# A change to a kernel

A Trainium2 kernel in Tile. Each change is traced through the code before it is run; then its result is given, and at the end why.

## The reference

~~~python
import jax, jax.numpy as jnp
from jax import lax
import numpy as np
D_MODEL = 1024
BATCH = 1
SEQ = 4096
DEPTH = 1
CHUNK = 64
Q_BLOCK = 128
EPS = 1e-6
N_HEADS_A = 8
N_KV_A = 2
HEAD_DIM = 64
ROT_DIM = HEAD_DIM // 4
ROPE_THETA = 500000.0
N_IDX_HEADS = 8
IDX_DIM = 32
IDX_ROT_DIM = IDX_DIM // 4
TOPK_MAX = 256
WIDTH_A = N_HEADS_A * HEAD_DIM
POOL_WINDOWS = (2, 4, 8, 16)
N_POOL_GROUPS = 4
POOL_GROUP_DIM = 128
WIDTH_B = N_POOL_GROUPS * POOL_GROUP_DIM
N_BRANCHES = 2
SPLIT_SIZES = (
    WIDTH_A,
    N_KV_A * HEAD_DIM,
    N_KV_A * HEAD_DIM,
    N_IDX_HEADS * IDX_DIM,
    IDX_DIM,
    N_IDX_HEADS,
    WIDTH_A,
    WIDTH_B,
    WIDTH_B,
    N_BRANCHES * D_MODEL,
)
D_IN = int(sum(SPLIT_SIZES))
SPLIT_POINTS = [int(s) for s in np.cumsum(SPLIT_SIZES)[:-1]]
kernel_name = "hybrid_dsa_pool_gated_block"
def rms_norm(t, g):
    tf = t.astype(jnp.float32)
    tf = tf * lax.rsqrt(jnp.mean(tf * tf, axis=-1, keepdims=True) + EPS)
    return (tf * g.astype(jnp.float32)).astype(t.dtype)
def rope_tables(positions, rot_dim):
    half = rot_dim // 2
    inv_freq = ROPE_THETA ** (-jnp.arange(half, dtype=jnp.float32) / half)
    ang = positions.astype(jnp.float32)[..., None] * inv_freq
    return jnp.cos(ang), jnp.sin(ang)
def apply_partial_rope(t, cos, sin):
    half = cos.shape[-1]
    tf = t.astype(jnp.float32)
    c = cos[:, :, None, :]
    s = sin[:, :, None, :]
    t1 = tf[..., :half]
    t2 = tf[..., half:2 * half]
    out = jnp.concatenate([t1 * c - t2 * s, t1 * s + t2 * c, tf[..., 2 * half:]], axis=-1)
    return out.astype(t.dtype)
def dsa_attention(q, k, v, qi, ki, wi, k_sel):
    B, S = q.shape[0], q.shape[1]
    n_blocks = S // Q_BLOCK
    rep = N_HEADS_A // N_KV_A
    key_chunk = jnp.arange(S) // CHUNK
    scale = HEAD_DIM ** -0.5
    def block(i):
        start = i * Q_BLOCK
        qb = lax.dynamic_slice_in_dim(q, start, Q_BLOCK, axis=1)
        qib = lax.dynamic_slice_in_dim(qi, start, Q_BLOCK, axis=1)
        wib = lax.dynamic_slice_in_dim(wi, start, Q_BLOCK, axis=1)
        q_chunk = (start + jnp.arange(Q_BLOCK)) // CHUNK
        allowed = key_chunk[None, :] <= q_chunk[:, None]
        logits = jnp.einsum('bqhd,bsd->bqhs', qib, ki)
        iscore = jnp.einsum('bqhs,bqh->bqs', jax.nn.relu(logits), wib).astype(jnp.float32)
        iscore = jnp.where(allowed[None], iscore, -jnp.inf)
        _, idx = lax.top_k(iscore, k_sel)
        valid = key_chunk[idx] <= q_chunk[None, :, None]
        kg = jax.vmap(lambda kb, ib: kb[ib])(k, idx)
        vg = jax.vmap(lambda vb, ib: vb[ib])(v, idx)
        qg = qb.reshape(B, Q_BLOCK, N_KV_A, rep, HEAD_DIM)
        s = jnp.einsum('bqgrd,bqkgd->bqgrk', qg, kg).astype(jnp.float32) * scale
        s = jnp.where(valid[:, :, None, None, :], s, -jnp.inf)
        p = jax.nn.softmax(s, axis=-1).astype(v.dtype)
        o = jnp.einsum('bqgrk,bqkgd->bqgrd', p, vg)
        return o.reshape(B, Q_BLOCK, N_HEADS_A * HEAD_DIM)
    out = lax.map(block, jnp.arange(n_blocks))
    return out.transpose(1, 0, 2, 3).reshape(B, S, N_HEADS_A * HEAD_DIM)
def multiscale_pool(u, pool_w, pool_scale):
    B, S = u.shape[0], u.shape[1]
    ug = u.astype(jnp.float32).reshape(B, S, N_POOL_GROUPS, POOL_GROUP_DIM)
    cs = jnp.cumsum(ug, axis=1)
    t = jnp.arange(S)
    outs = []
    for g, w in enumerate(POOL_WINDOWS):
        c = cs[:, :, g]
        lagged = jnp.pad(c, ((0, 0), (w, 0), (0, 0)))[:, :S]
        count = jnp.minimum(t + 1, w).astype(jnp.float32)[None, :, None]
        outs.append((c - lagged) / count - ug[:, :, g])
    pooled = jnp.stack(outs, axis=2).astype(u.dtype)
    mixed = jnp.einsum('bsgc,gcd->bsgd', pooled, pool_w)
    return mixed.reshape(B, S, WIDTH_B) * pool_scale
def setup_inputs(seed: int = 0) -> dict:
    key = jax.random.key(seed)
    ks = jax.random.split(key, 13)
    f32 = jnp.float32
    x = jax.random.normal(ks[0], (BATCH, SEQ, D_MODEL), f32)
    offsets = jax.random.randint(ks[1], (BATCH, 1), 0, 100000, dtype=jnp.int32)
    positions = (jnp.arange(SEQ, dtype=jnp.int32)[None, :] + offsets).astype(jnp.int32)
    norm_g = 1.0 + 0.02 * jax.random.normal(ks[2], (DEPTH, D_MODEL), f32)
    w_in = jax.random.normal(ks[3], (DEPTH, D_MODEL, D_IN), f32) * D_MODEL ** -0.5
    merge_bias = 0.02 * jax.random.normal(ks[4], (DEPTH, N_BRANCHES, D_MODEL), f32)
    q_norm_g = 1.0 + 0.02 * jax.random.normal(ks[5], (DEPTH, HEAD_DIM), f32)
    k_norm_g = 1.0 + 0.02 * jax.random.normal(ks[6], (DEPTH, HEAD_DIM), f32)
    pool_w = jax.random.normal(ks[7], (DEPTH, N_POOL_GROUPS, POOL_GROUP_DIM, POOL_GROUP_DIM), f32) * POOL_GROUP_DIM ** -0.5
    pool_scale = 1.0 + 0.1 * jax.random.normal(ks[8], (DEPTH, WIDTH_B), f32)
    w_branch_a = jax.random.normal(ks[9], (DEPTH, WIDTH_A, D_MODEL), f32) * WIDTH_A ** -0.5
    w_branch_b = jax.random.normal(ks[10], (DEPTH, WIDTH_B, D_MODEL), f32) * WIDTH_B ** -0.5
    w_out = jax.random.normal(ks[11], (DEPTH, D_MODEL, D_MODEL), f32) * D_MODEL ** -0.5
    return {"x": x, "positions": positions, "norm_g": norm_g, "w_in": w_in,
            "merge_bias": merge_bias, "q_norm_g": q_norm_g, "k_norm_g": k_norm_g,
            "pool_w": pool_w, "pool_scale": pool_scale, "w_branch_a": w_branch_a,
            "w_branch_b": w_branch_b, "w_out": w_out}
def reference(x, positions, norm_g, w_in, merge_bias, q_norm_g, k_norm_g, pool_w, pool_scale,
              w_branch_a, w_branch_b, w_out):
    B, S = x.shape[0], x.shape[1]
    k_sel = min(TOPK_MAX, S // 4)
    cos_a, sin_a = rope_tables(positions, ROT_DIM)
    cos_i, sin_i = rope_tables(positions, IDX_ROT_DIM)
    for layer in range(DEPTH):
        h = rms_norm(x, norm_g[layer])
        proj = h @ w_in[layer]
        q, k, v, qi, ki, wi, z_a, u_b, z_b, gates = jnp.split(proj, SPLIT_POINTS, axis=-1)
        q = q.reshape(B, S, N_HEADS_A, HEAD_DIM)
        k = k.reshape(B, S, N_KV_A, HEAD_DIM)
        v = v.reshape(B, S, N_KV_A, HEAD_DIM)
        q = apply_partial_rope(rms_norm(q, q_norm_g[layer]), cos_a, sin_a)
        k = apply_partial_rope(rms_norm(k, k_norm_g[layer]), cos_a, sin_a)
        qi = apply_partial_rope(qi.reshape(B, S, N_IDX_HEADS, IDX_DIM), cos_i, sin_i) * (IDX_DIM ** -0.5)
        ki = apply_partial_rope(ki[:, :, None, :], cos_i, sin_i)[:, :, 0, :]
        wi = wi * (N_IDX_HEADS ** -0.5)
        a = dsa_attention(q, k, v, qi, ki, wi, k_sel) * jax.nn.silu(z_a)
        b = multiscale_pool(u_b, pool_w[layer], pool_scale[layer]) * jax.nn.silu(z_b)
        g = jax.nn.sigmoid(gates.reshape(B, S, N_BRANCHES, D_MODEL) + merge_bias[layer])
        y = g[:, :, 0] * (a @ w_branch_a[layer]) + g[:, :, 1] * (b @ w_branch_b[layer])
        x = x + y @ w_out[layer]
    return x
_drawn_inputs = setup_inputs
def setup_inputs(seed=0):
    import zlib
    import numpy as np
    out = dict(_drawn_inputs(seed))
    spreads = {}
    factors = {'norm_g': 5.536, 'merge_bias': 8.0, 'q_norm_g': 8.0, 'k_norm_g': 8.0}
    for name, (base, spread) in spreads.items():
        noise = np.random.default_rng([zlib.crc32(name.encode()), seed]).standard_normal(out[name].shape)
        drawn = base * np.exp(spread * noise) if base else spread * noise
        out[name] = __import__('jax').numpy.asarray(drawn.astype(out[name].dtype))
    for name, factor in factors.items():
        out[name] = (out[name] * factor).astype(out[name].dtype)
    return out
~~~

## The kernel

This version passes the check below. Parts that the changes do not touch are left out, as marked.

~~~python
import math
from bisect import insort
from contextlib import ExitStack
from heapq import heappop, heappush
from statistics import NormalDist
import numpy as np
import concourse.bass as bass
import concourse.tile as tile
from concourse import mybir
F32 = mybir.dt.float32
F32R = mybir.dt.float32r
BF = mybir.dt.bfloat16
# ... lines 13 to 15 left out
OP = mybir.AluOpType
AX = mybir.AxisListType
PSUM = bass.MemoryType.PSUM
DRAM = bass.MemoryType.DRAM
S, D, P = 4096, 1024, 128
NB = S // P
KT = D // P
CH = 512
NCH = S // CH
EPS = 1e-6
C_Q, C_K, C_V, C_QI, C_KI, C_WI = 0, 512, 640, 768, 1024, 1056
C_ZA, C_U, C_ZB, C_GA, C_GB = 1064, 1576, 2088, 2600, 3624
NROW = 1064
# ... lines 29 to 36 left out
LAT = 0.1
# ... lines 38 to 40 left out
FD = 4
# ... lines 42 to 50 left out
PB = 1
SGB = 4
WR = 2
RL = 4
CHN = 4.0
RING = 9984
T_IN = 10.0
STR = 1.0
# ... lines 59 to 68 stand in the diff
    def __init__(self, ring, make):
        self.ring, self.make, self.users, self.t = ring, make, 0, None
class Step:
    def __init__(self, eng, cost, key, fn, after, use):
        self.eng, self.cost, self.key, self.fn, self.use = eng, cost, key, fn, use
        self.wait, self.then, self.ready = 0, [], 0.0
        for x in after:
            self.wait += 1
            x.then.append(self)
        for x in self.use:
            x.users += 1
class Plan:
    def __init__(self):
        self.room, self.make, self.rings, self.steps = {}, {}, {}, []
    def ring(self, name, bufs, make):
        self.room[name], self.make[name], self.rings[name] = bufs, make, []
    def new(self, name):
        return Tile_(name, self.make[name])
    def have(self, name, t=None):
        x = self.new(name)
        x.t = x.make() if t is None else t
        self.rings[name].append(x)
        return x
    def add(self, eng, cost, key, fn, after=(), new=(), use=()):
        s = Step(eng, cost, key, fn, [x for x in after if x is not None], (*new, *use))
        self.steps.append(s)
        return s
    def run(self, lat):
        ring = self.rings
        ready = {}
        busy = {}
        now, order, done, left = 0.0, 0, [], len(self.steps)
        seq = {id(s): i for i, s in enumerate(self.steps)}
        def push(s):
            insort(ready.setdefault(s.eng, []), (s.key, seq[id(s)], s.ready))
# ... lines 104 to 150 left out
class K:
    def __init__(self, tc, a):
        self.tc, self.nc, self.a = tc, tc.nc, a
        self.es = ExitStack()
        self.cp = self.es.enter_context(tc.tile_pool(name="consts", reuse_waits="tile", bufs=1))
        self.dp = self.es.enter_context(tc.tile_pool(name="scratch", bufs=1, space=DRAM))
    def consts(self):
        nc, cp, a = self.nc, self.cp, self.a
        self.esi = ExitStack()
        ci = self.ci = self.esi.enter_context(self.tc.tile_pool(name="constsi", reuse_waits="tile", bufs=1))
        self.flag = cp.tile([P, NB], F32, name="flag")
        self.es1 = ExitStack()
        c1 = self.es1.enter_context(self.tc.tile_pool(name="consts1", reuse_waits="tile", bufs=1))
# ... lines 164 to 174 left out
    def tables(self, pt):
        nc, a = self.nc, self.a
        with self.tc.tile_pool(name="prep", reuse_waits="tile", bufs=1) as sp:
            rows = sp.tile([28, P], F32, name="rows")
# ... lines 179 to 233 left out
    def mm3(self, out, lh, ll, rh, rl, kt):
        nc = self.nc
        for k in range(kt):
            nc.tensor.matmul(out, lh(k), rh(k), start=(k == 0), stop=False)
            nc.tensor.matmul(out, lh(k), rl(k), start=False, stop=False)
            nc.tensor.matmul(out, ll(k), rh(k), start=False, stop=(k == kt - 1))
    def phase1(self):
# ... lines 241 to 245 left out
        with ExitStack() as es:
            sp = es.enter_context(tc.tile_pool(name="p1", reuse_waits="tile", bufs=2))
            esx = ExitStack()
            xp = esx.enter_context(tc.tile_pool(name="p1x", reuse_waits="tile", bufs=2, side="right"))
            wp = es.enter_context(tc.tile_pool(name="p1w", reuse_waits="tile", bufs=1))
            pp = es.enter_context(tc.tile_pool(name="p1ps", reuse_waits="tile", bufs=2, space=PSUM))
            X, H, M, R, W = {}, {}, {}, {}, {}
            gn = xp.tile([P, D], F32, name="gn", bufs=1)
            def ep():
                esx.close()
                self.esr = ExitStack()
                self.early = self.esr.enter_context(tc.tile_pool(name="a2e", reuse_waits="tile", bufs=2, side="right"))
# ... lines 258 to 282 left out
            def project(t, key, c0=0, c1=None):
                if t not in M:
                    M[t] = (pp.tile([P, 1024], F32, name="ma"), pp.tile([P, 512], F32, name="mb"))
                hh, hl = H[t]
                wh, wl = W[key]
                c1 = c1 or wh.shape[2]
                m, o = {"q": (M[t][0], 0), "kv": (M[t][0], 512), "i": (M[t][1], 0)}[key]
                self.mm3(m[:, o + c0:o + c1], lambda k: hh[:, k], lambda k: hl[:, k], lambda k: wh[:, k, c0:c1],
                         lambda k: wl[:, k, c0:c1], KT)
# ... lines 292 to 335 left out
            def weights(key, c0, w):
# ... lines 337 to 340 left out
                for o in range(0, w, 128):
                    e = min(w, o + 128)
                    raw = xp.tile([P, KT, 128], F32, name="wraw", bufs=WR)
# ... lines 344 to 362 left out
            for f in range(2):
                fs = slice(f * 512, f * 512 + 512)
# ... lines 365 to 417 left out
    def on_early(self, part):
# ... lines 419 to 422 left out
        for c0 in ((C_U, C_ZB), (C_GA, C_GA + P), (C_GA + 2 * P,))[part]:
            raw = self.early.tile([P, KT, P], F32, name="wraw", bufs=2)
# ... lines 425 to 434 left out
    def split(self, pool, src, shape, name, bufs=2):
        nc = self.nc
        h = pool.tile(shape, F32R, name=name + "h", bufs=bufs)
        l = pool.tile(shape, F32R, name=name + "l", bufs=bufs)
        nc.scalar.activation(h, src, AF.Copy)
        nc.vector.tensor_tensor(l, src, h.bitcast(F32), op=OP.subtract)
        return h, l
    def guess(self, pl, new, ring, key):
# ... lines 443 to 458 left out
        m1 = 1 / math.sqrt(2 * math.pi)
        m2 = 0.5 - m1 * m1
        m3 = 2 * m1 - 1.5 * m1 + 2 * m1 ** 3
        pc = new("pd")
        def first():
            v.tensor_reduce(ks, self.qn2[:, :, 8], axis=AX.X, op=OP.add)
            v.memset(ones, 1.0 / (S * 32))
        def powers():
# ... lines 467 to 469 left out
            v.tensor_reduce(mu, a1, axis=AX.X, op=OP.add)
            v.tensor_reduce(sd, a2, axis=AX.X, op=OP.add)
            v.tensor_reduce(sk, a3, axis=AX.X, op=OP.add)
        def rest():
            v.tensor_scalar(sd, sd, 1e-20, None, op0=OP.max)
            v.reciprocal(t, sd)
            for _ in range(3):
# ... lines 477 to 483 left out
            v.scalar_tensor_tensor(self.T0, mu, m1, t, op0=OP.mult, op1=OP.add)
# ... lines 485 to 491 left out
        s = pl.add("act", 1.7, key, lambda: nc.scalar.activation(a1, self.qn2[:, :, 0:8], AF.Sqrt, scale=c), [s])
        s = pl.add("dve", 2.0, key, powers, [s])
        s = pl.add("act", 0.2, key, lambda: nc.scalar.activation(sd, sd, AF.Sqrt, scale=m2), [s])
        return pl.add("dve", 3.5, key, rest, [s])
    def phase_index(self):
        nc, tc, a = self.nc, self.tc, self.a
# ... lines 498 to 504 stand in the diff
        rp = es.enter_context(tc.tile_pool(name="a2r", reuse_waits="tile", bufs=1))
        pp = es.enter_context(tc.tile_pool(name="a2ps", reuse_waits="tile", bufs=1, space=PSUM))
        es.enter_context(tc.manual_schedule())
        pl = Plan()
        new = pl.new
        w2 = 2 * P
        hs = [P, 2, KT, P]
        for pool, rings in (
                (pp, {"ps": (2, [P, 1024], F32), "pd": (3, [P, CH], F32), "pt": (1, [P, 4, P], F32)}),
                (self.early, {"wraw": (2, [P, KT, P], F32), "wgh": (5, [P, KT, P], F32R), "wgl": (5, [P, KT, P], F32R),
                              "h00": (1, hs, F32R), "h10": (1, hs, F32R)}),
                (sp, {"h01": (1, hs, F32R), "h11": (1, hs, F32R), "qi": (2, [P, 296], F32), "q4": (2, [P, 4, 4, 32], F32),
                      "qT": (2, [P, 8, P], F32R), "rl": (RL, [P, 1024], F32), "sg": (1, [P, S], mybir.dt.float8e4),
# ... lines 518 to 525 stand in the diff
        v.memset(self.flag, 0.0)
        self.on_early(2)
        ring = rp.tile([P, RING], F32, name="ring")
        mk = [rp.tile([P, 6, 8], I32, name=f"mk{i}") for i in range(2)]
        groups = [[31], [30], [29], [28], [27], [26], [25], [24], [23], [22], [21], [19, 20],
                  [17, 18], [15, 16], [12, 13, 14], [9, 10, 11], [4, 5, 6, 7, 8], [2, 3]]
        where = {}
        for i, g in enumerate(groups):
            n = sum(P * (b + 1) for b in g)
            o = 0 if i % 2 == 0 else RING - n
            for b in g:
                where[b] = ring[:, o:o + P * (b + 1)]
# ... lines 538 to 549 left out
        for i in range(len(groups) + 1):
            t0.append(t0[-1] + span(i))
        r31 = new("qi")
        rows = slice(S - P, S)
        s0 = pl.add("dma", 0.8, -50, lambda: dma(r31.t, self.rowD[rows, C_QI:NROW]), use=[r31])
        k4, pk = new("q4"), new("pt")
        x31 = rp.tile([P, 9, 32], F32, name="si")
        s1 = pl.add("act", 0.4, -50, lambda: act.activation(
            x31, r31.t[:, 0:288].rearrange("p (h d) -> p h d", d=32), AF.Square), [s0], use=[r31])
        n1 = pl.add("dve", 0.4, -50, lambda: v.tensor_reduce(self.qn2[:, NB - 1], x31, axis=AX.X, op=OP.add), [s1])
        def spread():
            act.activation(k4.t[:, 0], bc(r31.t[:, None, 256:288], [P, 4, 32]), AF.Copy)
            act.activation(self.wi[:, NB - 1], r31.t[:, 288:296], AF.Copy)
        s2 = pl.add("act", 0.4, -50, spread, [s0], use=[r31, k4])
# ... lines 564 to 573 left out
        Q = {}
        def prep(b, key):
            q, t = new("qi"), new("qT")
            ld = pl.add("dma", 0.8, key - 10, lambda: dma(q.t[:, 0:256], self.rowD[b * P:(b + 1) * P, C_QI:C_QI + 256]),
                        use=[q])
            out = []
            for f in range(2):
# ... lines 581 to 585 left out
                def turn(q4=q4, pt=pt):
# ... lines 587 to 594 left out
        def scores(b, key, total, free):
            L = P * (b + 1)
            acc = where[b]
            t, have = Q[b]
            adds = []
            os_ = list(range(0, L, 1024))
            while os_:
                k = 3 if len(os_) == 3 else min(2, len(os_))
                some, os_ = os_[:k], os_[k:]
                prev, base = {}, {}
# ... lines 605 to 609 left out
                for h in range(8):
                    for o in some:
# ... lines 612 to 614 left out
                        def mm(ps=ps, o=o, n=n, h=h):
                            for s in range(0, n, 512):
                                e = min(n, s + 512)
                                pe.matmul(ps.t[:, s:e], t.t[:, h], self.kis[:, o + s:o + e], start=True, stop=True)
# ... lines 619 to 627 left out
        def topk(gi, key, scored):
# ... lines 629 to 632 left out
            tk = new("tk")
            nd, hi, lo, s1, s2 = (mk[gi % 2][:, i, :n] for i in range(5))
# ... lines 635 to 639 left out
            def start():
                T, A, B = one(0), two(1), two(3)
# ... lines 642 to 649 left out
            def update(i):
                T, A, B, cur, dd, z0, ss = one(0), two(1), two(3), two(5), two(7), one(11), one(12)
# ... lines 652 to 690 left out
            for i in range(7):
                ev = []
                for j, b in enumerate(g):
                    L = P * (b + 1)
                    sg = new("sg")
# ... lines 696 to 707 left out
        def finish(b, j, key, sg, tk, evals):
            L = P * (b + 1)
# ... lines 710 to 717 left out
            s0 = pl.add("dve", 0.4, key, begin, evals, use=[tk, v9])
# ... lines 719 to 735 left out
            s1 = pl.add("dve", 1.0, key, choose, pieces, use=[v9, cand, tk, sel, j9])
            out = []
            for p in range(n_p):
# ... lines 739 to 743 left out
                out.append(s)
                pl.add("dma", 1.0, key, lambda bt=bt, o=o, n=n: dma(self.biasD[b, :, o:o + n], bt.t[:, :n]), [s], use=[bt])
            return out
        ends, scored = [], {}
        for i, g in enumerate(groups):
# ... lines 749 to 757 left out
            ends.append(topk(i, t0[i + 1] - TKL, scored))
        self.dense(pl, new, rp)
        pl.run(LAT)
        es.close()
# ... lines 762 to 764 left out
    def dense(self, pl, new, rp):
        nc, a = self.nc, self.a
        v, act, pe, po, dma = nc.vector, nc.scalar, nc.tensor, nc.gpsimd, nc.sync.dma_start
        w_in = a["w_in"][0]
        w2 = 2 * P
        cols = {"u": lambda i: [(C_U + i * P, P)], "zb": lambda i: [(C_ZB + i * P, P)],
                "a": lambda i: [(C_GA + i * P, P)], "b": lambda i: [(C_GB + i * P, P)],
                "za": lambda i: [(C_ZA + i * 64, 64), (C_ZA + 256 + i * 64, 64)]}
        gates = [("a", i) for i in range(8)] + [("b", i) for i in range(8)] + [("za", i) for i in range(4)]
        sweeps = [[("u", g), ("zb", g)] + gates[3 * g:3 * g + 3] for g in range(4)] + [gates[12:16], gates[16:20]]
        halo, wm = [], []
        mr = pl.have("sgm").t.rearrange("p (g c) -> p g c", c=P)
        dma(mr, a["pool_w"][0].rearrange("g p c -> p g c"))
        for g in range(4):
            wm.append(self.split(rp, mr[:, g], [P, P], f"wm{g}", bufs=1))
# ... lines 780 to 786 stand in the diff
            u, sg, zs, x0, x1 = new("u"), new("sgm"), new("zsm"), new("s0"), new("s1")
            k = t - DEV
            def first():
                act.activation(u.t[:, 16:], pu.t[:, :w2], AF.Copy)
                act.activation(sg.t[:, :w2], pz.t[:, :w2], AF.Sigmoid)
            e0 = pl.add("pool", 0.17, k, lambda: po.tensor_copy(u.t[:, 0:16], halo[g]), [chain[g]], use=[u])
            e1 = pl.add("act", 0.62, k, first, done, use=[u, pu, pz, sg])
            def sums():
                po.tensor_copy(halo[g], u.t[:, w2:])
                cur, lo, sh = u.t, 0, 1
                for i in range(g + 1):
                    nx = (x0, x1)[i % 2].t
                    po.tensor_tensor(nx[:, lo + sh:], cur[:, lo + sh:], cur[:, lo:16 + w2 - sh], op=OP.add)
                    cur, lo, sh = nx, lo + sh, sh * 2
                if c == 0:
                    po.tensor_tensor(cur[:, 16:32], cur[:, 16:32], self.cst[:, 32 + 16 * g:48 + 16 * g], op=OP.mult)
            s = chain[g] = pl.add("pool", 0.2 + 0.69 * (g + 1), k, sums, [e0, e1], use=[u, x0] + ([x1] if g else []))
# ... lines 804 to 810 stand in the diff
            s = pl.add("pool", 0.69, k, lambda: po.tensor_tensor(pq.t, cur.t[:, 16:], ph.t.bitcast(F32), op=OP.subtract),
                       [s], use=[cur, ph, pq])
            s = pl.add("pe", 0.33, k, lambda: self.mm3(pm.t[:, :w2], lambda k: wm[g][0], lambda k: wm[g][1],
# ... lines 814 to 826 stand in the diff
            cs = slice(c * w2, (c + 1) * w2)
            if kind == "za":
                zs = new("zsm")
                s = pl.add("act", 0.36, k, lambda: act.activation(sg.t[:, :w2], pd.t[:, :w2], AF.Sigmoid), done,
                           use=[sg, pd])
                s = pl.add("dve", 0.34, k, lambda: v.tensor_tensor(zs.t, pd.t[:, :w2], sg.t[:, :w2], op=OP.mult), [s],
                           use=[sg, pd, zs])
                pl.add("dma", 0.7, k, lambda: dma(self.gD[16 + i, :, cs], zs.t), [s], use=[zs])
            else:
# ... lines 836 to 853 stand in the diff
                    o += w
            x = pl.add("dma", 2.8, t - WLD, load, use=[raw])
            h = pl.add("act", 0.95, t - WSP, lambda: act.activation(hi.t, raw.t, AF.Copy), [x], use=[raw, hi])
            l = pl.add("pool", 2.3, t - WSP, lambda: po.tensor_tensor(lo.t, raw.t, hi.t.bitcast(F32), op=OP.subtract),
                       [h], use=[raw, hi, lo])
            W[s, m] = (hi, lo, l)
# ... lines 860 to 866 stand in the diff
                    weight(s, m, kind, i, t + m * unit)
            for c in range(S // w2):
                H = []
                lds = []
                for i in range(2):
                    if s == c == 0:
                        H.append(pl.have(f"h{i}0", self.first_h[i]))
                        continue
                    h = new(f"h{i}{turn % 2}")
                    H.append(h)
                    lds.append(pl.add("dma", 5.4, t - HLD, lambda h=h, i=i, c=c: dma(
                        h.t.bitcast(F32), self.hD[i][c * 2:c * 2 + 2].rearrange("t p k n -> p t k n")), use=[h]))
                turn += 1
                pu = None
                for m, (kind, i) in enumerate(mine):
                    pd = new("pd")
                    wh, wl, have = W[s, m]
                    prev = None
                    for half in range(2):
                        def mm(half=half, pd=pd, wh=wh, wl=wl, H=H):
                            out = pd.t[:, :w2].rearrange("p (r n) -> p r n", n=P)
                            for k in range(4 * half, 4 * half + 4):
                                r1, r2 = H[0].t[:, :, k], H[1].t[:, :, k]
                                pe.matmul(out, wh.t[:, k], r1, start=(k == 0), stop=False)
                                pe.matmul(out, wh.t[:, k], r2, start=False, stop=False)
# ... lines 892 to 938 stand in the diff
            sp = es.enter_context(tc.tile_pool(name="x", reuse_waits="tile", bufs=1))
            pp = es.enter_context(tc.tile_pool(name="xps", reuse_waits="tile", bufs=1, space=PSUM))
            one = sp.tile([P, 1], F32, name="one")
            nc.vector.memset(one, 1.0)
            pc = pp.tile([1, NB], F32, name="pc")
            nc.tensor.matmul(pc, one, self.flag, start=True, stop=True)
            cnt = sp.tile([1, NB + 1], I32, name="cnt")
            tot = sp.tile([1, 1], F32, name="tot")
            nc.vector.tensor_reduce(tot, pc, axis=AX.X, op=OP.add)
            nc.vector.tensor_copy(cnt[:, 0:NB], pc)
            nc.vector.tensor_copy(cnt[:, NB:NB + 1], tot)
            total = nc.values_load(cnt[0:1, NB:NB + 1], min_val=0, max_val=S)
# ... lines 951 to 955 left out
    def exact_block(self, b):
        nc, tc, a = self.nc, self.tc, self.a
        v = nc.vector
        with ExitStack() as es:
            sp = es.enter_context(tc.tile_pool(name="xb", reuse_waits="tile", bufs=1))
            pp = es.enter_context(tc.tile_pool(name="xbps", reuse_waits="tile", bufs=1, space=PSUM))
# ... lines 962 to 969 left out
            for f in range(2):
                pt = pp.tile([P, 4, P], F32, name="pt")
# ... lines 972 to 980 left out
                key = sp.tile([P, 1024], F32, name="key")
# ... lines 982 to 1007 left out
    def phase_attention(self):
        nc, tc, a = self.nc, self.tc, self.a
        self.oD = self.dp.tile([4, P, S], F32, name="oD")
        es = ExitStack()
        sp = es.enter_context(tc.tile_pool(name="b", reuse_waits="tile", bufs=1))
        pp = es.enter_context(tc.tile_pool(name="bps", reuse_waits="tile", bufs=1, space=PSUM))
# ... lines 1014 to 1029 left out
        pl = Plan()
        new = pl.new
        for pool, rings in ((sp, shapes), (pp, banks)):
            for name, (bufs, shape, dt) in rings.items():
                pl.ring(name, bufs, lambda name=name, pool=pool, bufs=bufs, shape=shape, dt=dt: pool.tile(
                    shape, dt, name=name, bufs=bufs))
# ... lines 1036 to 1038 left out
        units = [(b, half) for b in range(NB) for half in range(2)]
        at = [0]
        for b, _ in units:
            at.append(at[-1] + b + 1)
        sp_dma = nc.sync.dma_start
        BI, Q, K_, M, BT, X = {}, {}, {}, {}, {}, {}
        def keys(b):
            rows = slice(b * P, (b + 1) * P)
            L = P * (b + 1)
# ... lines 1048 to 1050 left out
            def load():
                sp_dma(qk.t, self.rowD[rows, 0:640])
                sp_dma(vv[:, b], self.rowD[rows, C_V:C_V + 128])
            ld = pl.add("dma", 2.5, base - 8, load, new=[qk])
# ... lines 1055 to 1080 left out
        def flip(b, k0):
# ... lines 1082 to 1089 left out
            def turn():
# ... lines 1091 to 1098 left out
        def maxima(u):
            b, half = units[u]
            L = P * (b + 1)
            mf = new("mf")
            n_c = -(-L // 1024)
            base, span = (at[u - 1], at[u] - at[u - 1]) if u else (-1, 1)
            last = None
            for j in range(4):
                h = 2 * half + j % 2 + 4 * (j // 2)
                mx = new("mx")
                for c in range(n_c):
# ... lines 1110 to 1112 left out
                    def mm(ps=ps, o=o, n=n, h=h, j=j):
                        for s in range(0, n, 512):
                            e = min(n, s + 512)
                            pe.matmul(ps.t[:, s:e], Q[b][0].t[:, h], ks[:, j // 2, o + s:o + e], start=True, stop=True)
# ... lines 1117 to 1126 left out
            pm = new("st")
# ... lines 1128 to 1136 left out
        def softmax(u):
            b, half = units[u]
            qh, ql = Q[b]
            bt, turned = BT[b]
            acc, pv, prev, pvs, T, E = new("acc"), new("pv"), None, None, {}, {}
            end = at[u + 1]
            for kt in range(b + 1):
# ... lines 1144 to 1179 left out
                if p == 0:
                    prev = E[kt]
                    continue
                def add(tt=tt, p=p, r=r):
                    first = T[0].t if p == 1 else acc.t
                    if r:
                        nc.gpsimd.tensor_tensor(acc.t, first, tt.t, op=OP.add)
                    else:
                        if p == 1:
                            nc.gpsimd.tensor_copy(acc.t[:, 1], first[:, 1])
                        nc.gpsimd.tensor_tensor(acc.t[:, 0], first[:, 0], tt.t[:, 0], op=OP.add)
                prev = pl.add("pool", 2.3 if r else 1.23, i, add, [prev, E[kt], E[kt - r], E[0], E[1]],
# ... lines 1192 to 1201 left out
            s1 = pl.add("pe", 0.5, end + FD, sums, [prev], [ps], [x])
            s2 = pl.add("act", 0.27, end + FD, lambda: act.activation(sm.t, ps.t[:, 0:2], AF.Copy), [s1], [sm], [ps])
            pt, rl, r4, po = new("st"), new("rl"), new("r4"), new("st")
# ... lines 1205 to 1213 left out
            s5 = pl.add("act", 0.31, end + FD + FE, lambda: act.activation(r4.t, bc(rl.t[:, :, :, None], [P, 2, 2, 64]),
                                                                        AF.Copy), [s4], [r4], [rl])
            s6 = pl.add("pe", 0.22, end + FD + 2 * FE,
                        lambda: transpose2(po, lambda i: r4.t[:, i].rearrange("p g d -> p (g d)"), 2), [s5], [po], [r4])
            s7 = pl.add("dve", 0.34, end + FD + 2 * FE,
                        lambda: v.tensor_tensor(ov.t, po.t[:, 0:2], ov.t, op=OP.mult), [s6, evac], use=[po, ov])
            def store():
                for i in range(2):
                    sp_dma(self.oD[2 * half + i, :, b * P:(b + 1) * P], ov.t[:, i])
            pl.add("dma", 2.0, end, store, [s7], use=[ov])
# ... lines 1224 to 1230 left out
        pl.run(LAT)
        es.close()
    def half_query(self, pl, new, key, db, q2, qh, ql, f, done, transpose2):
        nc = self.nc
        pt = new("st")
        sl = slice(f * 4, f * 4 + 4)
        t = pl.add("pe", 0.43, key,
                   lambda: transpose2(pt, lambda h: q2.t[:, f * 4 + h].rearrange("p r d -> p (r d)"), 4),
                   [db], [pt], [q2])
        hi = pl.add("act", 0.48, key, lambda: nc.scalar.activation(qh.t[:, sl], pt.t, AF.Copy), [t],
                    [qh] if f == 0 else [], [pt] + ([qh] if f else []))
        lo = pl.add("dve", 0.61, key, lambda: nc.vector.tensor_tensor(ql.t[0:64, sl], pt.t[0:64],
                                                                    qh.t[0:64, sl].bitcast(F32), op=OP.subtract),
                    [hi], [ql] if f == 0 else [], [pt, qh] + ([ql] if f else []))
# ... lines 1245 to 1325 stand in the diff
    c[:, 0:12] = np.array(INV_FREQ, np.float32)
    c[:, 12:21] = np.arange(9)
    c[:, 21:30] = np.arange(9) - 1
    for g in range(4):
        w = 2 << g
        c[:, 32 + 16 * g:48 + 16 * g] = [w / min(t + 1, w) for t in range(16)]
    nd = NormalDist()
    target = 252.5
    for b in range(2, NB):
        for half in range(2):
            n = P * b + 64 * (half + 1)
# ... lines 1337 to 1339 left out
            for i, x in enumerate(v):
                c[64 * half:64 * half + 64, 96 + NB * i + b] = x
# ... lines 1342 to 1345 left out
NAMES = ("x", "positions", "norm_g", "w_in", "merge_bias", "q_norm_g", "k_norm_g", "pool_w", "pool_scale",
         "w_branch_a", "w_branch_b", "w_out")
def kernel(x, positions, norm_g, w_in, merge_bias, q_norm_g, k_norm_g, pool_w, pool_scale,
           w_branch_a, w_branch_b, w_out):
    import concourse.bacc as bacc
    from concourse.bass_utils import run_bass_kernel_spmd
    values = (x, positions, norm_g, w_in, merge_bias, q_norm_g, k_norm_g, pool_w, pool_scale,
              w_branch_a, w_branch_b, w_out)
# ... lines 1354 to 1356 left out
    a = {n: nc.dram_tensor(n, v.shape, mybir.dt.from_np(v.dtype), kind="ExternalInput").ap()
         for n, v in arrays.items()}
    a["out"] = nc.dram_tensor("out", x.shape, F32, kind="ExternalOutput").ap()
# ... lines 1360 to 1369 left out
~~~

## The check

Each version is built for the chip and then run in the instruction-level simulator with its race detector on. The run must end, and the outputs must be finite and agree with the reference within bounds. A version can fail by a data race, a semaphore race, a deadlock, NaN or inf, wrong values, a read of memory that it has not written, or a refusal by the build. The simulator fills memory that was never written with NaN and refuses most reads of bytes that still belong to an earlier tile. Tile gives a tile its slot at its first write; tiles of one tag take their slots in the order in which the code first writes them, while other ready work may be reordered; a deadlock over slots is found when the kernel is built.

## Change 1, to the kernel above

~~~diff
--- before.py
+++ after.py
@@ -59,10 +59,12 @@
 PRL = 30.0
 TKL = 30.0
 DEV = 30.0
-WLD = 40.0
-WSP = 20.0
+WLD = 150.0
+AB = 5
+YB = 16
+LDC = 10.0
+WSP = 100.0
 HLD = 20.0
-GLD = 3
 def bc(ap, shape):
     return ap.to_broadcast(shape)
 class Tile_:
@@ -498,7 +500,7 @@
         v, act, pe, po, dma = nc.vector, nc.scalar, nc.tensor, nc.gpsimd, nc.sync.dma_start
         self.biasD = self.dp.tile([NB, P, S], BF, name="biasD")
         self.gD = self.dp.tile([20, P, S], F32, name="gD")
-        self.bD = [self.dp.tile([4, P, S], F32, name=f"bD{i}") for i in range(2)]
+        self.bD = self.dp.tile([4, P, S], F32, name="bD")
         w_in = a["w_in"][0]
         es = ExitStack()
         sp = es.enter_context(tc.tile_pool(name="a2", reuse_waits="tile", bufs=1))
@@ -518,8 +520,7 @@
                       "v9": (2, [P, 9], F32), "cand": (2, [P, 32], F32), "sel": (2, [P, 4], F32), "j9": (2, [P, 9], F32),
                       "bt": (2, [P, 1024], BF), "u": (PB, [P, 16 + w2], F32), "s0": (PB, [P, 16 + w2], F32),
                       "s1": (PB, [P, 16 + w2], F32), "zsm": (3, [P, w2], F32), "sgm": (SGB, [P, CH], F32),
-                      "ph": (2, [P, w2], F32R), "pl": (2, [P, w2], F32R), "bh": (PB, [P, w2], F32R),
-                      "bl": (PB, [P, w2], F32R), "tk": (2, [P, 24, 8], F32)})):
+                      "ph": (2, [P, w2], F32R), "pl": (2, [P, w2], F32R), "tk": (2, [P, 24, 8], F32)})):
             for name, (bufs, shape, dt) in rings.items():
                 pl.ring(name, bufs, lambda name=name[:2] if name[0] == "h" else name, pool=pool, bufs=bufs, shape=shape,
                         dt=dt: pool.tile(shape, dt, name=name, bufs=bufs))
@@ -780,7 +781,6 @@
             hl = rp.tile([P, 16], F32, name=f"halo{g}")
             po.memset(hl, 0.0)
             halo.append(hl)
-        stored = {}
         chain = [None] * 4
         def pool(c, g, t, pu, pz, done):
             win = 2 << g
@@ -804,7 +804,7 @@
             m = pl.add("dve", 0.34, k, lambda: v.tensor_tensor(zs.t, pz.t[:, :w2], sg.t[:, :w2], op=OP.mult), [e1],
                        use=[pz, sg, zs])
             cur = (x0, x1)[g % 2]
-            ph, pq, pm, bh, bl = new("ph"), new("pl"), new("pd"), new("bh"), new("bl")
+            ph, pq, pm = new("ph"), new("pl"), new("pd")
             s = pl.add("dve", 0.4, k, lambda: v.scalar_tensor_tensor(
                 cur.t[:, 16:], cur.t[:, 16:], 1.0 / win, u.t[:, 16:], op0=OP.mult, op1=OP.subtract), [s], use=[cur, u])
             s = pl.add("act", 0.31, k, lambda: act.activation(ph.t, cur.t[:, 16:], AF.Copy), [s], use=[cur, ph])
@@ -814,13 +814,7 @@
                                                        lambda k: ph.t, lambda k: pq.t, 1), [s], use=[ph, pq, pm])
             s = pl.add("dve", 0.4, k, lambda: v.scalar_tensor_tensor(
                 zs.t, pm.t[:, :w2], self.col[:, 24 + g:25 + g], zs.t, op0=OP.mult, op1=OP.mult), [s, m], use=[pm, zs])
-            s = pl.add("act", 0.31, k, lambda: act.activation(bh.t, zs.t, AF.Copy), [s], use=[zs, bh])
-            s = pl.add("pool", 0.69, k, lambda: po.tensor_tensor(bl.t, zs.t, bh.t.bitcast(F32), op=OP.subtract), [s],
-                       use=[zs, bh, bl])
-            def store():
-                for i, x in enumerate((bh, bl)):
-                    dma(self.bD[i][g, :, c * w2:(c + 1) * w2], x.t.bitcast(F32))
-            stored["y", g, c] = pl.add("dma", 1.4, k, store, [s], use=[bh, bl])
+            pl.add("dma", 0.7, k, lambda: dma(self.bD[g, :, c * w2:(c + 1) * w2], zs.t), [s], use=[zs])
         def gate(c, kind, i, t, pd, done):
             sg = new("sgm")
             k = t - DEV
@@ -836,18 +830,13 @@
                 d = i + (0 if kind == "a" else 8)
                 s = pl.add("act", 0.36, k, lambda: act.activation(
                     sg.t[:, :w2], pd.t[:, :w2], AF.Sigmoid, bias=self.col[:, 8 + d:9 + d]), done, use=[sg, pd])
-                stored[d, c] = pl.add("dma", 0.7, k, lambda: dma(self.gD[d, :, cs], sg.t[:, :w2]), [s], use=[sg])
+                pl.add("dma", 0.7, k, lambda: dma(self.gD[d, :, cs], sg.t[:, :w2]), [s], use=[sg])
         W = {}
         for m, (h, l) in enumerate(self.first_w):
             W[0, m] = (pl.have("wgh", h), pl.have("wgl", l), None)
         def weight(s, m, kind, i, t):
             raw, hi, lo = new("wraw"), new("wgh"), new("wgl")
             def load():
-                if kind == "y":
-                    for q in range(2):
-                        c0 = (2 * i + q) * P
-                        dma(raw.t[:, 4 * q:4 * q + 4], a["w_branch_b"][0, :, c0:c0 + P].rearrange("(k p) c -> p k c", p=P))
-                    return
                 o = 0
                 for c0, w in cols[kind](i):
                     dma(raw.t[:, :, o:o + w], w_in[:, c0:c0 + w].rearrange("(k p) c -> p k c", p=P))
@@ -860,7 +849,6 @@
         turn = 0
         t = 0.0
         unit = 2.6
-        units = []
         for s, mine in enumerate(sweeps):
             for m, (kind, i) in enumerate(mine):
                 if s:
@@ -892,47 +880,12 @@
                                 pe.matmul(out, wl.t[:, k], r1, start=False, stop=(k == KT - 1))
                         prev = pl.add("pe", 1.29, t, mm, lds + [have, prev], use=[pd, wh, wl] + H)
                         t += unit / 2
-                    units.append(prev)
                     if kind == "u":
                         pu = (pd, prev)
                     elif kind == "zb":
                         pool(c, i, t, pu[0], pd, [pu[1], prev])
                     else:
                         gate(c, kind, i, t, pd, [prev])
-        s = len(sweeps)
-        for m in range(4):
-            weight(s, m, "y", m, t + 2 * m * unit)
-        for c in range(S // CH):
-            H, lds = [], []
-            for i in range(2):
-                h = new(f"h{i}{turn % 2}")
-                H.append(h)
-                lds.append(pl.add("dma", 5.4, t - HLD, lambda h=h, i=i, c=c: dma(
-                    h.t.rearrange("p r k n -> p (r k n)").rearrange("p (k n) -> p k n", n=CH).bitcast(F32),
-                    self.bD[i][:, :, c * CH:(c + 1) * CH].rearrange("k p n -> p k n")),
-                    [stored["y", g, 2 * c + r] for g in range(4) for r in range(2)], use=[h]))
-            turn += 1
-            for m in range(8):
-                gb, pd = new("sgm"), new("pd")
-                dst = self.gD[8 + m, :, c * CH:(c + 1) * CH]
-                ld = pl.add("dma", 1.4, t - 20, lambda gb=gb, dst=dst: dma(gb.t, dst),
-                            [stored[8 + m, 2 * c + r] for r in range(2)] + units[-GLD:][:1], use=[gb])
-                wh, wl, have = W[s, m // 2]
-                prev = None
-                for half in range(2):
-                    def mm(half=half, pd=pd, wh=wh, wl=wl, H=H, m=m):
-                        bh, bl = (h.t.rearrange("p r k n -> p (r k n)").rearrange("p (k n) -> p k n", n=CH) for h in H)
-                        for k in range(2 * half, 2 * half + 2):
-                            w = 4 * (m % 2) + k
-                            pe.matmul(pd.t, wh.t[:, w], bh[:, k], start=(k == 0), stop=False)
-                            pe.matmul(pd.t, wh.t[:, w], bl[:, k], start=False, stop=False)
-                            pe.matmul(pd.t, wl.t[:, w], bh[:, k], start=False, stop=(k == 3))
-                    prev = pl.add("pe", 1.29, t, mm, lds + [have, prev], use=[pd, wh, wl] + H)
-                    t += unit / 2
-                units.append(prev)
-                x = pl.add("dve", 0.61, t - DEV, lambda gb=gb, pd=pd: v.tensor_tensor(gb.t, pd.t, gb.t, op=OP.mult),
-                           [prev, ld], use=[gb, pd])
-                pl.add("dma", 1.4, t, lambda gb=gb, dst=dst: dma(dst, gb.t), [x], use=[gb])
     def phase_exact(self):
         nc, tc, a = self.nc, self.tc, self.a
         with ExitStack() as es:
@@ -1245,81 +1198,105 @@
         done.append(lo)
     def phase_out(self):
         nc, tc, a = self.nc, self.tc, self.a
+        v, act, pe, po, dma = nc.vector, nc.scalar, nc.tensor, nc.gpsimd, nc.sync.dma_start
         es = ExitStack()
-        sp = es.enter_context(tc.tile_pool(name="c", reuse_waits="tile", bufs=2))
         wp = es.enter_context(tc.tile_pool(name="cw", reuse_waits="tile", bufs=1))
-        pp = es.enter_context(tc.tile_pool(name="cps", reuse_waits="tile", bufs=2, space=PSUM))
-        v = nc.vector
+        sp = es.enter_context(tc.tile_pool(name="c", reuse_waits="tile", bufs=1))
+        pp = es.enter_context(tc.tile_pool(name="cps", reuse_waits="tile", bufs=1, space=PSUM))
+        es.enter_context(tc.manual_schedule())
         w2 = 2 * P
-        A, Y = {}, {}
-        def load(c):
+        pl = Plan()
+        new = pl.new
+        wo = [wp.tile([P, KT, D], F32R, name=f"wo{i}") for i in range(2)]
+        wa = [wp.tile([P, 4, D], F32R, name=f"wa{i}") for i in range(2)]
+        wb = [wp.tile([P, 4, D], F32R, name=f"wb{i}") for i in range(2)]
+        half = [P, w2]
+        for pool, rings in (
+                (sp, {"raw": (2, [P, D], F32), "o": (3, half, F32), "z": (3, half, F32), "ah": (AB, half, F32R),
+                      "al": (AB, half, F32R), "bh": (AB, half, F32R), "bl": (AB, half, F32R), "ga": (3, half, F32),
+                      "gb": (3, half, F32), "yh": (YB, half, F32R), "yl": (YB, half, F32R), "x": (2, [P, CH], F32)}),
+                (pp, {"pa": (4, [P, CH], F32), "po": (2, [P, CH], F32)})):
+            for name, (bufs, shape, dt) in rings.items():
+                pl.ring(name, bufs, lambda name=name, pool=pool, bufs=bufs, shape=shape, dt=dt: pool.tile(
+                    shape, dt, name=name, bufs=bufs))
+        def split(key, name, src, after):
+            h, l = new(name + "h"), new(name + "l")
+            s = pl.add("act", 0.31, key, lambda: act.activation(h.t, src.t, AF.Copy), after, use=[src, h])
+            return h, l, pl.add("dve", 0.34, key, lambda: v.tensor_tensor(l.t, src.t, h.t.bitcast(F32), op=OP.subtract),
+                                [s], use=[src, h, l])
+        def put(key, w, k, rows):
+            raw = new("raw")
+            def load():
+                for p0, r0, n, src in rows:
+                    dma(raw.t[p0:p0 + n], src[r0:r0 + n])
+            s = pl.add("dma", 2.8, key - 20, load, use=[raw])
+            s = pl.add("act", 0.95, key, lambda: act.activation(w[0][:, k], raw.t, AF.Copy), [s], use=[raw])
+            return pl.add("dve", 1.14, key, lambda: v.tensor_tensor(w[1][:, k], raw.t, w[0][:, k].bitcast(F32),
+                                                                  op=OP.subtract), [s], use=[raw])
+        def load(c, kk, key, branch):
             cs = slice(c * w2, (c + 1) * w2)
-            A[c] = []
-            for kk in range(4):
-                o = sp.tile([P, w2], F32, name="o", bufs=3)
-                nc.sync.dma_start(o, self.oD[kk, :, cs])
-                z = sp.tile([P, w2], F32, name="z", bufs=3)
-                nc.sync.dma_start(z, self.gD[16 + kk, :, cs])
-                v.tensor_tensor(o, o, z, op=OP.mult)
-                A[c].append(self.split(sp, o, [P, w2], "a", bufs=8))
-        wa_h = wp.tile([P, 4, D], F32R, name="wah")
-        wa_l = wp.tile([P, 4, D], F32R, name="wal")
-        wo_h = wp.tile([P, KT, D], F32R, name="woh")
-        wo_l = wp.tile([P, KT, D], F32R, name="wol")
-        def put(h, l, k, rows):
-            raw = sp.tile([P, D], F32, name="raw", bufs=4)
-            for p0, r0, n, src in rows:
-                nc.sync.dma_start(raw[p0:p0 + n], src[r0:r0 + n])
-            nc.scalar.activation(h[:, k], raw, AF.Copy)
-            v.tensor_tensor(l[:, k], raw, h[:, k].bitcast(F32), op=OP.subtract)
-        def branch(c):
+            o = new("o")
+            if branch == "b":
+                s = pl.add("dma", 0.7, key - 15, lambda: dma(o.t, self.bD[kk, :, cs]), use=[o])
+            else:
+                z = new("z")
+                s0 = pl.add("dma", 0.7, key - 15, lambda: dma(o.t, self.oD[kk, :, cs]), use=[o])
+                s1 = pl.add("dma", 0.7, key - 15, lambda: dma(z.t, self.gD[16 + kk, :, cs]), use=[z])
+                s = pl.add("dve", 0.34, key, lambda: v.tensor_tensor(o.t, o.t, z.t, op=OP.mult), [s0, s1], use=[o, z])
+            return split(key, branch, o, [s])
+        def product(n, out, l, r, after, key, use, cols):
+            s = None
+            for i in range(0, n, 4):
+                def mm(i=i):
+                    for k in range(i, i + 4):
+                        pe.matmul(out(), l(k, 0), r(k, 0), start=(k == 0), stop=False)
+                        pe.matmul(out(), l(k, 0), r(k, 1), start=False, stop=False)
+                        pe.matmul(out(), l(k, 1), r(k, 0), start=False, stop=(k == n - 1))
+                s = pl.add("pe", 12 * cols * 0.42e-3, key, mm, [s] + after[i:] if i == 0 else [s], use=use)
+            return s
+        n_c = S // w2
+        src = a["w_branch_a"][0]
+        wa_s = [put(0, wa, k, [(0, k * 64, 64, src), (64, 256 + k * 64, 64, src)]) for k in range(4)]
+        wb_s = [put(1, wb, k, [(0, k * P, P, a["w_branch_b"][0])]) for k in range(4)]
+        wo_s = [put(8, wo, k, [(0, k * P, P, a["w_out"][0])]) for k in range(KT)]
+        T = 41.3
+        s1 = None
+        for c in range(n_c):
             cs = slice(c * w2, (c + 1) * w2)
-            Y[c] = []
+            X = {b: [load(c, kk, c * T - LDC, b) for kk in range(4)] for b in "ab"}
+            Y = []
             for m in range(8):
-                ga = sp.tile([P, w2], F32, name="ga", bufs=3)
-                nc.sync.dma_start(ga, self.gD[m, :, cs])
-                yb = sp.tile([P, w2], F32, name="yb", bufs=3)
-                nc.sync.dma_start(yb, self.gD[8 + m, :, cs])
+                key = c * T + m * T / 8
                 ms = slice(m * P, (m + 1) * P)
-                pa = pp.tile([P, w2], F32, name="pa", bufs=4)
-                self.mm3(pa, lambda k: wa_h[:, k, ms], lambda k: wa_l[:, k, ms], lambda k: A[c][k][0],
-                         lambda k: A[c][k][1], 4)
-                v.tensor_tensor(ga, pa, ga, op=OP.mult)
-                nc.gpsimd.tensor_tensor(ga, ga, yb, op=OP.add)
-                Y[c].append(self.split(sp, ga, [P, w2], "y", bufs=17))
-                yield
-        def project(c):
-            for t in range(2):
+                out = []
+                for b, d, w, ready in (("a", m, wa, wa_s), ("b", 8 + m, wb, wb_s)):
+                    g, pa = new("g" + b), new("pa")
+                    s0 = pl.add("dma", 0.7, key - 15, lambda g=g, d=d, cs=cs: dma(g.t, self.gD[d, :, cs]), use=[g])
+                    x = X[b]
+                    s1 = product(4, lambda pa=pa: pa.t[:, :w2], lambda k, i, w=w, ms=ms: w[i][:, k, ms],
+                                 lambda k, i, x=x: x[k][i].t, ready + [y[2] for y in x] + [s1], key,
+                                 [pa] + [h for y in x for h in y[:2]], w2)
+                    out.append((g, pl.add("dve", 0.34, key, lambda g=g, pa=pa: v.tensor_tensor(
+                        g.t, pa.t[:, :w2], g.t, op=OP.mult), [s0, s1], use=[g, pa])))
+                (ga, m0), (gb, m1) = out
+                s = pl.add("pool", 0.62, key, lambda ga=ga, gb=gb: po.tensor_tensor(ga.t, ga.t, gb.t, op=OP.add), [m0, m1],
+                           use=[ga, gb])
+                Y.append(split(key, "y", ga, [s]))
+            for i in range(4):
+                t, f = divmod(i, 2)
+                key = (c + 1) * T + (i + 0.3) * T / 4
                 rows = slice(c * w2 + t * P, c * w2 + (t + 1) * P)
-                for f in range(2):
-                    fs = slice(f * 512, f * 512 + 512)
-                    x = sp.tile([P, 512], F32, name="x", bufs=3)
-                    nc.sync.dma_start(x, a["x"][0, rows, fs])
-                    po = pp.tile([P, 512], F32, name="po")
-                    ts = slice(t * P, (t + 1) * P)
-                    self.mm3(po, lambda k: Y[c][k][0][:, ts], lambda k: Y[c][k][1][:, ts], lambda k: wo_h[:, k, fs],
-                             lambda k: wo_l[:, k, fs], KT)
-                    v.tensor_tensor(x, po, x, op=OP.add)
-                    nc.sync.dma_start(a["out"][0, rows, fs], x)
-                    yield
-        n_c = S // w2
-        for kk in range(4):
-            src = a["w_branch_a"][0]
-            put(wa_h, wa_l, kk, [(0, kk * 64, 64, src), (64, 256 + kk * 64, 64, src)])
-        load(0)
-        for _ in branch(0):
-            pass
-        load(1)
-        for k in range(KT):
-            put(wo_h, wo_l, k, [(0, k * P, P, a["w_out"][0])])
-        for c in range(n_c):
-            b = branch(c + 1) if c + 1 < n_c else iter(())
-            if c + 2 < n_c:
-                load(c + 2)
-            next(b, None)
-            for _ in project(c):
-                next(b, None)
-                next(b, None)
+                fs = slice(f * CH, (f + 1) * CH)
+                ts = slice(t * P, (t + 1) * P)
+                x, p = new("x"), new("po")
+                s0 = pl.add("dma", 1.4, key - 15, lambda x=x, rows=rows, fs=fs: dma(x.t, a["x"][0, rows, fs]), use=[x])
+                s2 = product(KT, lambda p=p: p.t, lambda k, i, ts=ts, Y=Y: Y[k][i].t[:, ts],
+                             lambda k, i, fs=fs: wo[i][:, k, fs], wo_s + [y[2] for y in Y], key,
+                             [p] + [h for y in Y for h in y[:2]], CH)
+                s = pl.add("dve", 0.61, key, lambda x=x, p=p: v.tensor_tensor(x.t, p.t, x.t, op=OP.add), [s0, s2],
+                           use=[x, p])
+                pl.add("dma", 1.4, key, lambda x=x, rows=rows, fs=fs: dma(a["out"][0, rows, fs], x.t), [s], use=[x])
+        pl.run(LAT)
         es.close()
 def cst_array():
     c = np.zeros((P, 100 + 8 * NB), np.float32)
~~~

### Trace

1. The hunks, in order.
 - Constants: `WLD` 40→150, `WSP` 20→100; new `AB=5`, `YB=16`, `LDC=10.0`; `GLD` removed.
 - `bD`: two DRAM tiles become one `[4, P, S]`.
 - Rings `bh`, `bl` leave the index plan.
 - `stored` is removed; `pool` stores `zs` straight to `bD[g]`; `gate` drops its dictionary entry.
 - The "y" case of `weight`, the `units` list and the whole final sweep in `dense` go.
 - `phase_out` is rewritten on a `Plan` under `manual_schedule`, with weights `wo`, `wa`, `wb`, fourteen rings and both branch products.

2. Names. Does anything still use what was removed? `GLD` was printed only in `units[-GLD:][:1]`, and `units` only in the same block and its appends. All are gone. `stored` had two writers and the final sweep as reader, all gone. `self.bD[i]` was read only in the final sweep. `turn` is still initialised and stepped. No printed name dangles.

3. Dense stores. `pool` runs for every "zb", g = 0..3, c = 0..15, and writes `bD[g, :, c*256:(c+1)*256]`. Trip g=0,c=0 covers columns 0..255, and c=15 covers 3840..4095, so all of `bD` is written. `gates` holds 8+8+4 entries: sweeps 0..3 take entries 0..11, then 12..15 and 16..19. `gD` rows 0..7, 8..15 and 16..19 are each written for 16 c. Previously rows 8..15 were overwritten with gate times product; now they stay plain sigmoids, which the new reader must allow for.

4. Is `zs` safe until its store? The dve step scaling by `pm` writes it, and the DMA step lists that step and `use=[zs]`, so it is freed only after the store. Can three `zsm` slots jam? `m` takes a slot after `e1`, and `e1` needs `u`, of which there is `PB=1`. Each later pool unit waits for `u`, whose last use is the subtract step. That step needs no `zsm`, and the `za` gate frees its slot after one store. The chain always drains.

5. Larger lead times. Weights of sweep s≥1 load at key t-150 into `wraw` (2), split at t-100 into `wgh`/`wgl` (5). Sweep length is 5·2.6·16 = 208, so the split becomes ready while all five slots are held. The same held at t-20 for m=0, since slots are released at the last c only. `wraw` has no other user in the plan, and the matmuls that release `wgh` need no `wraw`. Waiting splits cannot hold back their releasers through a ring. How `run` skips a blocked head is in the left out lines 104 to 150.

6. SBUF in `phase_out`, per partition. `wo`: 2·8·1024·4 = 65,536. `wa`: 32,768. `wb`: 32,768. `raw`: 2·4096 = 8,192. The 1,024-byte rings: o3+z3+ah5+al5+bh5+bl5+ga3+gb3+yh16+yl16 = 64, so 65,536. `x`: 2·2048 = 4,096. Sum 208,896 bytes = 204 KiB. The Trainium skill's SBUF page gives about 208 KiB usable, leaving about 3,900 bytes for the `consts` pool. `flag` is 128 bytes; the constant array is (100+256)·4 = 1,424 bytes if kept whole; a column tile and an identity would be some hundreds more. That lands near 2 to 3 KiB. Other contents are in left out lines 164 to 174; `constsi` and `consts1` have their own stacks, so bulk data need not live in `consts`. The printed figures fit, with a narrow margin.

7. PSUM: `pa` 4 banks, `po` 2 banks, 6 of 8. A `pa` tile is `[P, 512]` fp32 = 2 KiB, used in its first 256 columns. Each accumulation group has its own bank, so interleaving a projection with a branch product clears nothing foreign.

8. `product` values. For n=4, i=0 only: k=0 starts, k=3 stops. For n=8: i=0 gives k 0..3, i=4 gives 4..7, stop at 7; the second step waits on `[s]`. `[s] + after[i:] if i == 0 else [s]` parses as intended; `None` is filtered in `Plan.add`. Terms are hh, hl, lh, as in `mm3`. Branch: weight slice `[128, 128]` stationary, x `[128, 256]` moving, output `[128, 256]`. Projection: `Y[k][i].t[:, ts]` `[128,128]`, `wo[i][:, k, fs]` `[128,512]`, output `[128,512]`.

9. Late binding. Could loop variables be read stale when `run` calls the functions? In `phase_out`, `g,d,cs`, `pa`, `w,ms`, `x`, `ga,gb`, `ts,Y`, `fs`, `rows`, `p` are all default arguments. `load`, `put`, `split` and `product` close over their own locals. The inner `cs` in `load` is local. `.t` is read lazily, inside `mm`. Nothing is stale.

10. Mathematics. `wa` rows k: 64k and 256+64k, matching `gD[16+k]` column order (`C_ZA + i*64`, `C_ZA + 256 + i*64`). `wb` rows kP match pool group k. Result: ga·(A·wa)+gb·(B·wb), then times `wo`, plus x. Row 8+m is now the raw gate that step 3 left, so it is multiplied exactly once.

11. Dependencies. The product waits for each `y[2]` (dve low half, after the act high half) and for every weight step. The gate multiply waits for `s0` and `s1`; `m0` is captured before `s1` is rebound. The output add waits for `s0, s2`, the store for the add. `wo`, `wa`, `wb` are filled once and never reused. DRAM reads of `gD`, `bD`, `oD` follow writes of earlier phases through tiles of the `scratch` pool, whose accesses are tracked.

12. Ring deadlock with `AB=5`. Chunk c holds four `ah`; c+1's a0 takes the fifth. Then a1, a2, a3 of c+1 can hold all three `o` slots waiting for `ah`. What frees `ah` is the m=7 a-product of chunk c, needing `pa`, `ga`, and the b products, whose bh of chunk c were already split. None needs `o`. After that a1..a3 proceed, then b0..b3. Could c+2 steal? Its loads have keys 41.3 higher and `o` is taken in key order, so c+1's eight come first. The act queue likewise prefers the lower key, and one of five `ah` goes to c+2 only after a3.

13. `YB=16`. Chunks c and c+1 fill 16 `yh`. Chunk c+2's first split waits for projection c, keys up to (c+1)T+0.825T, needing `x`, `po`, `wo`; none is held by the waiting branch work (`pa`, `ga`, `gb`). At c=15 projection has no later branch and drains. `raw` (2) serves 16 loads in key order and is freed by the dve split.

14. Engine rules. `po.tensor_tensor` touches only SBUF `ga`, `gb`; PSUM is read by dve with a single PSUM input. DMAs touch SBUF and DRAM with equal dtypes.

15. Forecast. No fault was followed to a failure. The riskiest new accesses are the 204 KiB of weights and rings, closed by the sum in step 6 up to unseen constants, and the five-slot operand rings, closed by `o` being taken in key order and by the releasing product needing no `o`. A pass is expected, with a space refusal as the main alternative.

Verdict before the run: it passes the check (chance of passing: 80 in 100).

### Result

The version passed the check.

## Why change 1 passed

A near version gave wrong values:

~~~text
output 0 (1, 4096, 1024): relative error 8.865e-01 (under 2e-2 is asked for); farthest at (0, 117, 877): 37.02941131591797 for -61.224891662597656
~~~

From that version to this one:

~~~diff
--- before.py
+++ after.py
@@ -1272,5 +1272,5 @@
                 for b, d, w, ready in (("a", m, wa, wa_s), ("b", 8 + m, wb, wb_s)):
                     g, pa = new("g" + b), new("pa")
-                    s0 = pl.add("dma", 0.7, key - 15, lambda g=g, d=d: dma(g.t, self.gD[d, :, cs]), use=[g])
+                    s0 = pl.add("dma", 0.7, key - 15, lambda g=g, d=d, cs=cs: dma(g.t, self.gD[d, :, cs]), use=[g])
                     x = X[b]
                     s1 = product(4, lambda pa=pa: pa.t[:, :w2], lambda k, i, w=w, ms=ms: w[i][:, k, ms],
@@ -1279,6 +1279,6 @@
                     out.append((g, pl.add("dve", 0.34, key, lambda g=g, pa=pa: v.tensor_tensor(
                         g.t, pa.t[:, :w2], g.t, op=OP.mult), [s0, s1], use=[g, pa])))
-                (ga, s0), (gb, s1) = out
-                s = pl.add("pool", 0.62, key, lambda ga=ga, gb=gb: po.tensor_tensor(ga.t, ga.t, gb.t, op=OP.add), [s0, s1],
+                (ga, m0), (gb, m1) = out
+                s = pl.add("pool", 0.62, key, lambda ga=ga, gb=gb: po.tensor_tensor(ga.t, ga.t, gb.t, op=OP.add), [m0, m1],
                            use=[ga, gb])
                 Y.append(split(key, "y", ga, [s]))
~~~

The lambdas given to `pl.add` do not run where they are written. They run inside `pl.run(LAT)`, after `for c in range(n_c)` has ended. A name that such a lambda takes from `phase_out` then holds its last value.

In the near version the gate load was `lambda g=g, d=d: dma(g.t, self.gD[d, :, cs])`. By then `cs` is the slice for c = 15, columns 3840 to 4095. Each chunk's `ga` and `gb` would therefore load the gates of the last 256 tokens. Those are written, finite sigmoids in tiles of the right shape, so only the values can go wrong. The message shows exactly that: relative error 8.865e-01, farthest at token 117, which is in chunk 0. That error would follow for chunks 0 to 14 and not for 15; a per-chunk comparison was not run.

The passing line adds `cs=cs`, which fixes the slice when the lambda is made. `load` has its own local `cs`, and the output steps bind `rows`, `fs`, `ts` and `Y`.

The other edit, `(ga, m0), (gb, m1) = out`, stops `s1` from becoming the vector multiply that the next product waits for. That changes ordering, not the slice read. It was not run alone.

The deciding rule, Python's late binding of closures, comes from the code.

On a chip. No chip run of this version is shown, and a pass in the simulator leaves that open.

The trace in hindsight. The forecast was right. Step 9 decided it: it asks about stale loop variables and names `g,d,cs` among the default arguments.

Step 5 is false in one place: "Sweep length is 5·2.6·16 = 208" holds for sweeps 0 to 3 only. Sweeps 4 and 5 have four units, so 4·2.6·16 = 166.4, and before sweep 5 four weight slots are held, not five. Its conclusion stands.

Steps 5, 12 and 13 lean on how `run` picks ready steps, in left-out lines. Step 6 guesses at the contents of `consts`. The pass settles that the rings drain in the build and that the 208,896 bytes fit beside them.

To carry over. When direct code is rewritten as lambdas that a plan runs after its loops, check that each loop variable in a lambda, slices such as `cs` included, is bound as a default argument or is local to a helper called once per trip.
